# A change to a kernel

A Trainium2 kernel in raw Bass. Each change is traced through the code before it is run; then its result is given, and at the end why.

## The inputs

From the reference program:

~~~python
D_MODEL = 2048
BATCH = 1
SEQ = 512
DEPTH = 1
DEC_BATCH = 8
DEC_SEQ = 4
PAST_LEN = 4096
PAGE_SIZE = 128
MIX_WIDTH = D_MODEL
GROUP_WIDTH = MIX_WIDTH // 4
HEAD_DIM = 128
N_HEADS_GRP = GROUP_WIDTH // HEAD_DIM
CHUNK_A = 128
POOL_WINDOWS = (2, 4, 8, 16)
POOL_STATE = max(POOL_WINDOWS) - 1
MLSTM_CHUNK = 64
CONV_W = 3
D_FF = ((8 * D_MODEL // 3) + 127) // 128 * 128
N_MEM = 256
MEM_HEADS = 4
MEM_HEAD_DIM = 128
MEM_WIDTH = MEM_HEADS * MEM_HEAD_DIM
N_IN = 10 * GROUP_WIDTH + 2 * N_HEADS_GRP
EPS = 1e-6
kernel_name = 'hybrid_headgroup_decoder_step'
~~~

The reference program's inputs, by name, type and shape:

~~~text
x_prompt: float32 [1, 512, 2048]
x_sample: float32 [8, 4, 2048]
mem_prompt: float32 [1, 256, 2048]
state_pool: float32 [1, 8, 15, 512]
state_conv: float32 [1, 8, 2, 512]
state_mlstm_c: float32 [1, 8, 4, 128, 128]
state_mlstm_n: float32 [1, 8, 4, 128]
state_mlstm_m: float32 [1, 8, 4]
state_ffn_conv: float32 [1, 8, 2, 11008]
cache_mem_k: float32 [1, 8, 256, 4, 128]
cache_mem_v: float32 [1, 8, 256, 4, 128]
norm_mix: float32 [1, 2048]
w_in: float32 [1, 2048, 5128]
w_s: float32 [1, 4, 128, 128]
b_s: float32 [1, 4, 128]
w_pool: float32 [1, 4, 128, 128]
pool_scale: float32 [1, 512]
b_gate: float32 [1, 8]
mlstm_norm: float32 [1, 512]
w_dconv: float32 [1, 3, 512]
w_out: float32 [1, 2048, 2048]
mem_norm: float32 [1, 2048]
w_kv: float32 [1, 2048, 1024]
norm_cross: float32 [1, 2048]
w_q: float32 [1, 2048, 512]
w_o: float32 [1, 512, 2048]
norm_ffn: float32 [1, 2048]
w_up: float32 [1, 2048, 11008]
w_fconv: float32 [1, 3, 11008]
w_down: float32 [1, 5504, 2048]
final_norm: float32 [2048]
~~~

## The kernel

This version passes the check below. Parts that the changes do not touch are left out, as marked.

~~~python
from contextlib import ExitStack
import numpy as np
import concourse.bass as bass
from concourse import mybir
F32 = mybir.dt.float32
F32R = mybir.dt.float32r
ALU = mybir.AluOpType
ACT = mybir.ActivationFunctionType
AX = mybir.AxisListType
P = 128
D = 2048
KD = D // P
SEQ = 512
NB, NT = 8, 4
NS = NB * NT
T = SEQ + NS
TH = T // 2
H = 4
GW = H * P
NM = 256
MT = NM // P
DFF = 5504
JF = DFF // P
CH = SEQ // P
PST = 15
EPS = 1e-6
SCALE = float(P) ** -0.5
# ... lines 28 to 39 left out
U_OUT, O_OUT = U_MIX + 2 * PAN * H, O_MIX + PAN * H
U_Q, O_Q = U_OUT + 2 * KD, O_OUT + KD
U_O, O_O = U_Q + 2 * H, O_Q + H
# ... lines 43 to 56 left out
C_INV = C_PW + H
C_EPS = C_INV + (PST + 1) * H
N_CST = C_EPS + 2
V_MEM, V_MIX, V_CROSS, V_FFN, V_FIN = [KD * n for n in range(5)]
# ... lines 61 to 66 left out
ES = PST + NT
PEXT = EP + NB * ES
CP = 2 + SEQ
CS = 2 + NT
CEXT = CP + NB * CS
CV = CEXT - 2
class Index:
# ... lines 74 to 81 left out
    def mod(self, m):
        assert self.step % m == 0
        return self.const % m
    def over(self, m):
        assert self.step % m == 0
# ... lines 87 to 89 left out
class Chain:
    def __init__(self, eng, sem):
        self.eng, self.sem, self.at = eng, sem, Index(0)
    def __call__(self, ins):
        ins.then_inc(self.sem, 1)
        self.at = self.at + 1
# ... lines 96 to 98 left out
        self.at = Index(self.at.const - first * per, reg, per)
    def leave(self, times, first=0):
        used = self.at.const - (self.start - first * self.per)
        assert used == self.per, f"links in a round: {used}, not {self.per}"
        self.at = Index(self.start + times * self.per)
class Place:
    def __init__(self, at, spans):
        self.at, self.spans = at, [list(s) for s in spans]
    def take(self, name, shape, dt=F32):
        n = -(-int(np.prod(shape[1:])) * 4 // 32) * 32
        for s in self.spans:
            if s[1] - s[0] >= n:
                s[0] += n
                return self.at(name, s[0] - n, shape, dt)
        raise ValueError(f"no room for {name}")
def build(nc, ins, outs):
    ctx = ExitStack()
    with ctx:
        def sem(name):
            return ctx.enter_context(nc.semaphore(name))
        base = -(-nc.sbuf_base // 64) * 64
        def at(name, offset, shape, dt=F32):
            return nc.alloc_sbuf_tensor_at(name, shape, dt, offset=base + offset)
        ACT_B, UNIT_B = KD * T * 4, UB * P * 4
        R_X = 0
        R_AH = R_X + ACT_B
        R_AL = R_AH + ACT_B
        R_Y = R_AL + ACT_B
        R_RAW = R_Y + ACT_B
        R_WH = R_RAW + RING * UNIT_B
# ... lines 129 to 131 left out
        R_RSTD = R_VEC + -(-N_VEC * 4 // 32) * 32
        R_SQA = R_RSTD + T * 4
        R_MKV = R_SQA + T * 4
        R_FREE = R_MKV + 2 * H * NM * 4
# ... lines 136 to 139 left out
        a_lo = at("a_lo", R_AL, [P, KD, T], F32R)
        m_raw = at("m_raw", R_AL, [P, KD, NM])
        y_t = at("y_t", R_Y, [P, KD, T])
        m_hi = at("m_hi", R_Y, [P, KD, NM], F32R)
        m_lo = at("m_lo", R_Y + KD * NM * 4, [P, KD, NM], F32R)
        kc_t = at("kc_t", R_Y, [P, H, NB, NM])
        h_hi = at("h_hi", R_Y, [P, GRP, T], F32R)
        h_lo = at("h_lo", R_Y + GRP * T * 4, [P, GRP, T], F32R)
        l_hi = at("l_hi", R_AH, [P, LDN_UNITS - RING, UB * P], F32R)
        l_lo = at("l_lo", R_AL, [P, LDN_UNITS - RING, UB * P], F32R)
        w_raw = at("w_raw", R_RAW, [P, RING, UB * P])
# ... lines 151 to 155 left out
        sq_sum = at("sq_sum", R_SQA, [P, T])
        mk_t = at("mk_t", R_MKV, [P, H, NM])
        mv_t = at("mv_t", R_MKV + H * NM * 4, [P, MT, GW])
        sq_tmp = at("sq_tmp", R_SQT, [P, 2, T])
        vt_mem = at("vt_mem", R_FREE, [P, H, NM])
        rstd_m = rstd[:, 0:NM]
        assert R_FREE + H * NM * 4 <= R_SQT
        mix = Place(at, [(R_X, R_AH), (R_FREE, R_END)])
# ... lines 164 to 187 left out
        gt = Place(at, [(R_X + 3 * T * 4, R_AH)])
        gate = gt.take("gate", [P, T])
        scan_p = [gt.take(f"scan_p{n}", [H, CH, P // 2 + P]) for n in range(2)]
        scan_s = [gt.take(f"scan_s{n}", [H, NB, 2 + NT]) for n in range(2)]
# ... lines 192 to 199 left out
        q_t = at("q_t", R_FREE, [P, H, T])
        assert R_FREE + H * T * 4 <= R_END
        vc_t = at("vc_t", R_AH, [P, NB, MT, GW])
        assert NB * MT * GW * 4 + 2 * NB * NS * 4 <= ACT_B and MT * GW == H * NM
        R_O = R_AL + FREE_LO * T * 4
        o_hi = at("o_hi", R_O, [P, H, T], F32R)
        o_lo = at("o_lo", R_O + H * T * 4, [P, H, T], F32R)
        cross = Place(at, [(R_AL, R_O)])
        prob = [cross.take(f"prob{n}", [P, H, NM]) for n in range(2)]
        prob_t = [cross.take(f"prob_t{n}", [P, H * MT, P]) for n in range(2)]
        top = [cross.take(f"top{n}", [P, H]) for n in range(2)]
# ... lines 211 to 217 stand in the diff
        ext = [ffn.take(f"ext{n}", [P, CEXT]) for n in range(2)]
        cv = [ffn.take(f"cv{n}", [P, CEXT]) for n in range(2)]
        ps_out = ctx.enter_context(nc.psum_tensor("ps_out", [P, 4, 512], F32))
        ps_a = ctx.enter_context(nc.psum_tensor("ps_a", [P, 2, 512], F32))
        ps_b = ctx.enter_context(nc.psum_tensor("ps_b", [P, 2, 512], F32))
        b4, b5, b6, b7 = ps_a[:, 0, :], ps_a[:, 1, :], ps_b[:, 0, :], ps_b[:, 1, :]
# ... lines 224 to 229 stand in the diff
        half_used = sem("half_used")
        evacuated = sem("evacuated")
        cst_in = sem("cst_in")
        mem_in = [sem(f"mem_in{n}") for n in range(4)]
        x_in = [sem(f"x_in{n}") for n in range(4)]
        x_back = [sem(f"x_back{n}") for n in range(4)]
        act_hi = sem("act_hi")
        act_lo = sem("act_lo")
        sq_done = sem("sq_done")
        sq_added = sem("sq_added")
        ssq = sem("ssq")
# ... lines 241 to 287 left out
        kc_in = sem("kc_in")
        vc_in = sem("vc_in")
        pad_zero = sem("pad_zero")
        pad_ready = sem("pad_ready")
        scored = sem("scored")
        topped = sem("topped")
        exped = sem("exped")
        normed = sem("normed")
        turned = sem("turned")
        turn_a = sem("turn_a")
        turn_v = sem("turn_v")
# ... lines 299 to 304 stand in the diff
        h_prod = sem("h_prod")
        h_hi_done = sem("h_hi_done")
        h_lo_done = sem("h_lo_done")
        y_done = sem("y_done")
        y_out = sem("y_out")
        stored = sem("stored")
        dve_order = sem("dve_order")
        wall, x_d = ins["wall"], ins["x"]
        scratch = nc.dram_tensor("gate_rows", (H, 3, T), F32, kind="Internal").ap()
        K_MEM, K_MIX, K_Y, K_CROSS, K_FFN = [KD * n for n in range(5)]
        S_MEM, S_MIX, S_CROSS, S_FFN, S_FIN = range(5)
# ... lines 316 to 319 left out
        def out_view(o):
            q = o.mod(2)
            return ps_out[:, 2 * q:2 * q + 2, 0:TH]
        def out_bank(o, n):
            return ps_out[:, 2 * o.mod(2) + n, :]
# ... lines 325 to 328 left out
        def last_bank(i):
            return ps_out[:, (2 * (O_LDN % 2) + i) % 4, 0:TH]
        def half(ap, n):
            return ap[:, n * TH:(n + 1) * TH]
        def smp(ap, before):
            return ap[:, before + SEQ:before + SEQ + NB * (before + NT)].rearrange("p (b t) -> p b t", t=before + NT)
        def by_smp(ap):
            return ap.rearrange("p (b t) -> p b t", t=NT)
# ... lines 337 to 377 left out
        def _(pool):
# ... lines 379 to 382 left out
            def squares(group, n):
                if group:
                    pool.wait_ge(ssq, group)
# ... lines 386 to 394 left out
            squares(S_MEM, NM)
            squares(S_MIX, T)
            pool.wait_ge(evacuated, O_MEM + H)
            store(outs["mem_k"], mk_t[:, :, :])
            pool.wait_ge(mv_ready, MT)
            store(outs["mem_v"], mv_t[:, :, :])
# ... lines 401 to 423 left out
            def head_stores(h, i):
# ... lines 425 to 428 left out
                pool.dma_start(outs["pool_s"][h], smp(pe1, PST)[:, :, NT:NT + PST]).then_inc(pool_out, 16)
# ... lines 430 to 437 left out
                pool.dma_start(outs["conv_s"][h], smp(dx_e, 2)[:, :, NT:NT + 2]).then_inc(conv_out, 16)
# ... lines 439 to 443 left out
                pool.wait_ge(conv_out, (i + 1).times(32).value())
            head_loads(0, Index(0))
            with pool.Fori(0, H - 1) as h:
                head_stores(h, Index(0, h, 1))
                head_loads(h + 1, Index(1, h, 1))
            head_stores(H - 1, Index(H - 1))
            for n in range(4):
                pool.dma_start(x_t[:, 4 * n:4 * n + 4, :], x_d[:, 4 * n:4 * n + 4, :]).then_inc(x_back[n], 16)
# ... lines 452 to 463 stand in the diff
            squares(S_FFN, T)
            pool.wait_ge(h_lo_done, 2 * JF)
            store(outs["ffn_st"], f_state[:, :, :])
            for n in range(2):
                for k in range(KD):
                    c = (S_FIN + n) * KD + k
                    pool.wait_ge(sq_done, c + 1)
                    if k == 0:
# ... lines 472 to 483 left out
        def _(act):
            def split_hi(n):
# ... lines 486 to 491 left out
                nc.scalar.activation(split_place(n)[0], w_raw[:, s, :], ACT.Copy).then_inc(hi_ready, 1)
# ... lines 493 to 500 left out
            def rms_root(group, dst, n=T):
                act.wait_ge(ssq, group + 1)
                nc.scalar.activation(halves(dst), ps_b[:, :, 0:n // 2], ACT.Sqrt, bias=eps(),
                                     scale=1.0 / D).then_inc(root, 1)
            def act_chunks(u, src, dst, gain=None, before={}):
                for k in range(KD):
# ... lines 507 to 510 left out
                    scale = 1.0 if gain is None else vec[:, gain + k:gain + k + 1]
                    nc.scalar.activation(dst[:, k, :], src[:, k, :], ACT.Copy, scale=scale).then_inc(act_hi, 1)
# ... lines 513 to 516 left out
            for k in range(KD):
                if k % 4 == 0:
                    act.wait_ge(mem_in[k // 4], 16)
                nc.scalar.activation(m_hi[:, k, :], m_raw[:, k, :], ACT.Copy,
                                     scale=vec[:, V_MEM + k:V_MEM + k + 1]).then_inc(act_hi, 1)
                square(k, m_raw[:, k, :], NM)
# ... lines 523 to 527 left out
            for o in range(1, 8):
                splits(Index(U_MEM + 2 * o))
                if o == 1:
                    rms_root(S_MEM, rstd_m, NM)
                for k in range(done, min(done + 3, KD) if o > 1 else 0):
                    if k % 4 == 0:
                        act.wait_ge(x_in[k // 4], 16)
                    nc.scalar.activation(a_hi[:, k, :], x_t[:, k, :], ACT.Copy,
                                         scale=vec[:, V_MIX + k:V_MIX + k + 1]).then_inc(act_hi, 1)
# ... lines 537 to 540 left out
            for m in range(MT):
                nc.scalar.activation(mv_t[:, m, :], ps_a[:, m, :], ACT.Copy).then_inc(mv_ready, 1)
            rms_root(S_MIX, rstd[:, :])
            def o_or_u(j):
                act.wait_ge(evacuated, O_PRE + j + 1)
# ... lines 546 to 553 left out
            nc.scalar.activation(m_row[:, :], f_row[:, :], ACT.Exp).then_inc(f_exp, 1)
# ... lines 555 to 560 left out
            nc.scalar.activation(r3[:, 1, :], r3[:, 1, :], ACT.Exp, scale=-1.0).then_inc(g_exps, 1)
            nc.scalar.activation(r3[:, 2, :], w_row[:, :], ACT.Exp, scale=-1.0).then_inc(g_exps, 1)
            nc.scalar.activation(b_row[:, :], b_row[:, :], ACT.Exp).then_inc(g_exps, 1)
# ... lines 564 to 569 left out
            nc.scalar.activation(cols[:, :, 0:CH, :], by_tok[:, :, 0:CH, :], ACT.Copy).then_inc(g_cols, 1)
            nc.scalar.activation(cols[0:NS, :, CH, :], by_tok[0:NS, :, CH, :], ACT.Copy).then_inc(g_cols, 1)
            o_or_u(7)
            with act.Fori(0, H) as h:
# ... lines 574 to 581 left out
                nc.scalar.activation(dmat[:, :, :], dmat[:, :, :], ACT.Exp).then_inc(decayed, 1)
                nc.scalar.activation(dmat_s[:, :], dmat_s[:, :], ACT.Exp).then_inc(decayed, 1)
                slot(4)
                act.wait_ge(tok_tr, (i + 1).value())
                for c in range(CH):
                    nc.scalar.activation(k_tok[:, c, :], b4[:, P * c:P * c + P], ACT.Copy,
                                         scale=cols[:, 1, c, bass.ds(h, 1)]).then_inc(k_copied, 1)
                nc.scalar.activation(k_tok[0:NS, CH, :], b6[0:NS, 0:P], ACT.Copy,
                                     scale=cols[0:NS, 1, CH, bass.ds(h, 1)]).then_inc(k_copied, 1)
                act.wait_ge(evacuated, (i.times(PAN) + O_MIX + 4).value())
# ... lines 592 to 598 left out
                nc.scalar.activation(va_tok[:, 0:CH, :].rearrange("p c d -> p (c d)"), b4, ACT.Copy).then_inc(va_copied, 1)
                nc.scalar.activation(va_tok[0:NS, CH, :], b5[0:NS, 0:P], ACT.Copy).then_inc(va_copied, 1)
                nc.scalar.activation(q_in[:, 0:SEQ], b7, ACT.Sqrt, bias=eps(), scale=1.0 / P).then_inc(h_root, 1)
                nc.scalar.activation(q_in[:, SEQ:T], b6[:, 0:NS], ACT.Sqrt, bias=eps(), scale=1.0 / P).then_inc(h_root, 1)
# ... lines 603 to 608 left out
            def square_x(first, group, m):
                act.wait_ge(evacuated, (m + (first + 1)).value())
# ... lines 611 to 613 left out
            square_x(O_OUT, S_CROSS, Index(0))
            splits(Index(U_OUT + 2))
            square_x(O_OUT, S_CROSS, Index(1))
            with act.Fori(1, KD // 2 - 1) as m:
                for j in range(2):
                    splits(Index(U_OUT + 2 * j, m, 4))
                    square_x(O_OUT, S_CROSS, Index(j, m, 2))
            splits(Index(U_OUT + 2 * (KD - 2)))
            square_x(O_OUT, S_CROSS, Index(KD - 2))
            splits(Index(U_OUT + 2 * (KD - 1)))
            act_chunks(U_Q, x_t, a_hi, V_CROSS, before={12: lambda: square_x(O_OUT, S_CROSS, Index(KD - 1))})
            for m in range(1, H):
                splits(Index(U_Q + 2 * m))
# ... lines 627 to 654 stand in the diff
                square_x(O_O, S_FFN, Index(m))
                nc.scalar.activation(a_hi[:, m, :], x_t[:, m, :], ACT.Copy,
                                     scale=vec[:, V_FFN + m:V_FFN + m + 1]).then_inc(act_hi, 1)
            split_hi(Index(U_FFN + 2))
            split_hi(Index(U_FFN + 3))
            def hidden(u0, j, c, first):
                if not (first and j == 0):
                    splits(u0 + 4 * j)
                if first and j == 0:
# ... lines 664 to 668 left out
                nc.scalar.activation(h_hi[:, j, 0:SEQ], cv[0][:, 0:SEQ], ACT.Copy).then_inc(h_hi_done, 1)
                nc.scalar.activation(by_smp(h_hi[:, j, SEQ:T]), smp(cv[0], 2)[:, :, 0:NT], ACT.Copy).then_inc(h_hi_done, 1)
# ... lines 671 to 680 left out
            def final_root(n):
                act.wait_ge(ssq, S_FIN + n + 1)
                nc.scalar.activation(half(rstd, n), ps_b[:, n, 0:TH], ACT.Sqrt, bias=eps(), scale=1.0 / D).then_inc(root, 1)
            def final_square(i):
                n, m = divmod(i, KD)
                act.wait_ge(evacuated, O_LDN + i + 1)
# ... lines 687 to 700 left out
        def _(pe):
            def ident(n=P):
                return cst[0:n, C_ID:C_ID + n]
# ... lines 704 to 722 left out
            def free(o):
                if o.reg is not None or o.const >= 2:
                    pe.wait_ge(evacuated, (o - 1).value())
# ... lines 726 to 738 left out
            def sum_squares(group, n=T):
                pe.wait_ge(sq_added, (group + 1) * KD)
                for k in range(2):
                    m = nc.tensor.matmul(ps_b[:, k, 0:n // 2], ones(), sq_sum[:, k * n // 2:(k + 1) * n // 2],
                                         start=True, stop=True)
                m.then_inc(ssq, 1)
            def keep_warm(n):
                for _ in range(n):
                    nc.tensor.matmul(b4[:, 0:P], ident(), ones(), start=True, stop=True)
            pe.wait_ge(cst_in, 32)
            keep_warm(WARM_FIRST)
            for o in range(8):
                output(Index(O_MEM + o), Index(U_MEM + 2 * o), m_hi, m_lo, (1, NM),
                       chunk_waits(K_MEM) if o == 0 else None, (lambda: sum_squares(S_MEM, NM)) if o == 1 else None)
            output(Index(O_GATE), Index(U_GATE), a_hi, a_lo, wait_chunk=chunk_waits(K_MIX))
            pe.wait_ge(evacuated, O_MEM + 8)
            for h in range(H):
                for m in range(MT):
                    t = nc.tensor.transpose(ps_a[:, m, P * h:P * h + P], vt_mem[:, h, P * m:P * m + P], ident())
# ... lines 758 to 760 left out
            def gates_by_token():
                pe.wait_ge(g_exps, 3)
                pe.wait_ge(mv_ready, MT)
                for q, row in enumerate((a_row, b_row)):
                    for c in range(CH + 1):
                        r = P if c < CH else NS
                        n = (q * (CH + 1) + c) * H
                        t = nc.tensor.transpose(b4[0:r, n:n + H], row[:, P * c:P * c + r], ident(H))
                t.then_inc(g_tr, 1)
            def head(h, i):
# ... lines 771 to 776 left out
                pe.wait_ge(evacuated, (i.times(PAN) + O_MIX + 3).value())
                for c in range(CH):
                    nc.tensor.transpose(b4[:, P * c:P * c + P], qkv[:, 1, P * c:P * c + P], ident())
                    nc.tensor.transpose(b5[:, P * c:P * c + P], qkv[:, 2, P * c:P * c + P], ident())
                    nc.tensor.matmul(b7[:, P * c:P * c + P], qkv[:, 1, P * c:P * c + P], qkv[:, 0, P * c:P * c + P],
                                     start=True, stop=True)
                nc.tensor.transpose(b6[0:NS, 0:P], qkv[:, 1, SEQ:T], ident())
                nc.tensor.transpose(b6[0:NS, P:2 * P], qkv[:, 2, SEQ:T], ident())
                nc.tensor.matmul(b6[0:NS, 2 * P:2 * P + NS], qkv[:, 1, SEQ:T], qkv[:, 0, SEQ:T],
# ... lines 786 to 790 left out
                for c in range(CH):
                    nc.tensor.matmul(b4[:, P * c:P * c + P], k_tok[:, c, :], v_tok[:, c, :], start=True, stop=True)
                    nc.tensor.matmul(b7[:, c:c + 1], k_tok[:, c, :], ones(P, 1), start=True, stop=True)
                nc.tensor.matmul(b7[:, CH:CH + NB], k_tok[0:NS, CH, :], cst[0:NS, C_BLK:C_BLK + NB],
                                 start=True, stop=True)
                nc.tensor.matmul(b6, k_tok[0:NS, CH, :], vws[0][0:NS, :], start=True, stop=True)
                nc.tensor.matmul(b5[:, 64:64 + NS], ones(NS), dmat_s[:, :], start=True, stop=False)
                nc.tensor.matmul(b5[:, 64:64 + NS], ones(), nq[:, :], start=False, stop=True)
                for b in range(NB):
                    t0 = NT * b
                    nc.tensor.matmul(b5[:, t0:t0 + NT], c_smp[:, b, :], q_in[:, SEQ + t0:SEQ + t0 + NT],
# ... lines 802 to 812 left out
                nc.tensor.matmul(b7, ones(), den_t, start=True, stop=True)
                nc.tensor.matmul(b6, k_tok[0:NS, CH, :], vws[1][0:NS, :], start=True, stop=True).then_inc(sums, 1)
# ... lines 815 to 817 left out
                nc.tensor.matmul(b7, ones(), q_in[:, 0:SEQ], start=True, stop=True)
                nc.tensor.matmul(b6[:, 0:NS], ones(), q_in[:, SEQ:T], start=True, stop=True)
                pe.wait_ge(v_act, (i + 1).value())
                for c in range(CH):
                    nc.tensor.transpose(b4[:, P * c:P * c + P], va_t[:, P * c:P * c + P], ident())
                nc.tensor.transpose(b5[0:NS, 0:P], va_t[:, SEQ:T], ident()).then_inc(va_tr, 1)
# ... lines 824 to 832 left out
                nc.tensor.matmul(b6[:, 0:TH], wp_t[:, :], y_t[:, y_at("B", h), 0:TH], start=True, stop=True)
                nc.tensor.matmul(b7[:, 0:TH], wp_t[:, :], y_t[:, y_at("B", h), TH:T], start=True, stop=True).then_inc(mixed, 1)
# ... lines 835 to 845 left out
            output(Index(O_Q), Index(U_Q), a_hi, a_lo, wait_chunk=chunk_waits(K_CROSS))
            pe.wait_ge(a_done, H)
            pe.wait_ge(b_done, H)
            sum_squares(S_CROSS)
            for m in range(1, H):
                output(Index(O_Q + m), Index(U_Q + 2 * m), a_hi, a_lo)
            pe.wait_ge(evacuated, O_Q + H - 1)
            def scores(i):
# ... lines 854 to 907 stand in the diff
                blocks(Index(O_O + m), Index(U_O + m // 2), [(a + c, c, c == 0, c == H - 1, c == H - 1) for c in range(H)],
                       o_hi, o_lo, (2, TH))
            output(Index(O_FFN), Index(U_FFN), a_hi, a_lo, wait_chunk=chunk_waits(K_FFN))
            sum_squares(S_FFN)
            def hidden_waits(c0):
                def wait(c):
                    pe.wait_ge(h_hi_done, (c0 + c + 1).times(2).value())
                    pe.wait_ge(h_lo_done, (c0 + c + 1).times(2).value())
# ... lines 916 to 955 left out
            def final_sum(n):
                pe.wait_ge(sq_added, (S_FIN + n + 1) * KD)
                nc.tensor.matmul(ps_b[:, n, 0:TH], ones(), half(sq_sum, n), start=True, stop=True).then_inc(ssq, 1)
            keep_warm(WARM_LAST)
            for i in range(4):
                pe.wait_ge(evacuated, O_LDN - 1 + i // 2)
# ... lines 962 to 964 left out
            for i in range(4, 2 * KD):
                pe.wait_ge(evacuated, O_LDN + i - 3)
# ... lines 967 to 971 left out
        def _(dve):
            tt, ts, stt = nc.vector.tensor_tensor, nc.vector.tensor_scalar, nc.vector.scalar_tensor_tensor
            copy = nc.vector.tensor_copy
            link = Chain(dve, dve_order)
            def splits(u, n=2):
                for k in range(2, n + 2):
# ... lines 978 to 982 left out
                    tt(lo, w_raw[:, s, :], hi, ALU.subtract).then_inc(lo_ready, 1)
            def chunk_lo(count, dst, src, hi, gain=None):
                dve.wait_ge(act_hi, count + 1)
                if gain is None:
                    tt(dst, src, hi, ALU.subtract).then_inc(act_lo, 1)
                else:
                    stt(dst, src, vec[:, gain:gain + 1], hi, ALU.mult, ALU.subtract).then_inc(act_lo, 1)
            def inv_root(group, r):
                dve.wait_ge(root, group + 1)
                nc.vector.reciprocal(r, r).then_inc(rstd_ready, 1)
# ... lines 993 to 995 left out
            def evac(o, u, dst):
                summed(u)
                tt(halves(dst), out_view(o), halves(rstd[:, :]), ALU.mult).then_inc(evacuated, 1)
            def evac_ext(o, u, dst, before):
# ... lines 1000 to 1002 left out
                tt(smp(dst, before)[:, :, before:before + NT], by_smp(out_bank(o, 1)[:, SEQ - TH:TH]),
                   by_smp(rstd[:, SEQ:T]), ALU.mult).then_inc(evacuated, 1)
                dve.wait_ge(evacuated, (o + 1).value())
            def add_to_x(o, m):
                tt(halves(x_t[:, m, :]), out_view(o), halves(x_t[:, m, :]), ALU.add).then_inc(evacuated, 1)
            def conv3(dst, src, taps):
                n = CEXT - 2
                link(ts(dst[:, 0:n], src[:, 0:n], taps(0), None, ALU.mult))
# ... lines 1011 to 1020 left out
            def mem_out(o):
                summed(Index(U_MEM + 2 * o + 1))
                dst = mk_t[:, o, :] if o < H else vt_mem[:, o - H, :]
                tt(dst, out_bank(Index(o), 0)[:, 0:NM], rstd_m, ALU.mult).then_inc(evacuated, 1)
# ... lines 1025 to 1037 left out
            def scan(bufs, pad, shifts, op):
                a, b = bufs
                for s in shifts:
                    n = a.shape[2]
                    link(tt(b[:, :, pad:n], a[:, :, pad:n], a[:, :, pad - s:n - s], op))
                    a, b = b, a
                return a[:, :, pad:n]
# ... lines 1045 to 1047 left out
            def gates_1():
                dve.wait_ge(mv_ready, MT)
# ... lines 1050 to 1053 left out
                dve.wait_ge(evacuated, O_GATE + 1)
                link(ts(gate[:, :], gate[:, :], vec[:, V_BG:V_BG + 1], None, ALU.add))
                link(copy(b_row[:, :], gate[32:32 + H, :]))
                stt(f_row[:, :], b_row[:, :], -1.0, b_row[:, :], ALU.mult, ALU.min).then_inc(f_ready, 1)
                dve.wait_ge(f_exp, 1)
                ts(m_row[:, :], m_row[:, :], 1.0, None, ALU.add).then_inc(f_exp1, 1)
            def gates_2():
                dve.wait_ge(f_log, 1)
                lp, ls = scan_p[0][:, :, P // 2:], scan_s[0][:, :, 2:]
                stt(lp, by_chunk(b_row[:, 0:SEQ]), 0.0, by_chunk(w_row[:, 0:SEQ]), ALU.min, ALU.subtract)
                link(stt(ls, by_smp(b_row[:, SEQ:T]), 0.0, by_smp(w_row[:, SEQ:T]), ALU.min, ALU.subtract))
                bp = scan(scan_p, P // 2, SHIFTS_P, ALU.add)
                bs = scan(scan_s, 2, SHIFTS_S, ALU.add)
                copy(by_chunk(b_row[:, 0:SEQ]), bp)
                link(copy(by_smp(b_row[:, SEQ:T]), bs))
                link(tt(a_row[:, :], gate[0:H, :], b_row[:, :], ALU.subtract))
            def gates_3():
# ... lines 1071 to 1074 left out
                copy(scan_p[0][:, :, P // 2:], by_chunk(a_row[:, 0:SEQ]))
                link(copy(scan_s[0][:, :, 2:], by_smp(a_row[:, SEQ:T])))
# ... lines 1077 to 1079 left out
                for c in range(CH):
                    t1 = P * c + P
                    link(ts(m_row[:, P * c:t1], top_p[:, c, :], m_prev[:, c:c + 1], None, ALU.max))
# ... lines 1083 to 1085 left out
                link(tt(by_smp(m_row[:, SEQ:T]), top_s, ms_in[:, :].unsqueeze(2).broadcast_to([H, NB, NT]), ALU.max))
            def gates_4():
                m_p, m_s = by_chunk(m_row[:, 0:SEQ]), by_smp(m_row[:, SEQ:T])
                ts(r3[:, 0, :], m_row[:, :], -1.0, None, ALU.mult)
                tt(by_chunk(r3[:, 1, 0:SEQ]), m_p, m_prev[:, :].unsqueeze(2).broadcast_to([H, CH, P]), ALU.subtract)
                tt(by_smp(r3[:, 1, SEQ:T]), m_s, ms_in[:, :].unsqueeze(2).broadcast_to([H, NB, NT]), ALU.subtract)
                link(tt(w_row[:, :], b_row[:, :], m_row[:, :], ALU.add))
                tt(by_chunk(b_row[:, 0:SEQ]), by_chunk(a_row[:, 0:SEQ]), m_p[:, :, P - 1:P].broadcast_to([H, CH, P]),
                   ALU.subtract)
                tt(by_smp(b_row[:, SEQ:T]), by_smp(a_row[:, SEQ:T]), m_s[:, :, NT - 1:NT].broadcast_to([H, NB, NT]),
                   ALU.subtract).then_inc(g_rows, 1)
# ... lines 1097 to 1113 left out
            def head(h, i, last=False):
# ... lines 1115 to 1124 left out
                stt(halves(qkv[:, 1, :]), out_view(o_(1)), SCALE, halves(rstd[:, :]), ALU.mult, ALU.mult)\
                    .then_inc(evacuated, 1)
                splits(u_(2))
                evac(o_(2), u_(2) + 1, qkv[:, 2, :])
                dve.wait_ge(evacuated, (o_(2) + 1).value())
                dve.wait_ge(rows_in, (i + 1).times(16).value())
                link(tt(q_in[:, :], qkv[:, 0, :], rows[:, 1, :], ALU.mult))
                tt(by_smp(nq[:, :]), by_smp(q_in[:, SEQ:T]),
                   n_smp[:, h, :].unsqueeze(2).broadcast_to([P, NB, NT]), ALU.mult)
                for c in range(CH):
                    ts(dmat[:, c, :], rows[:, 0, P * c:P * c + P], cols[:, 0, c, bass.ds(h, 1)], 0.0, ALU.add, ALU.min)
                ts(dmat_s[:, :], rows[0:NS, 0, SEQ:T], cols[0:NS, 0, CH, bass.ds(h, 1)], 0.0, ALU.add, ALU.min)\
# ... lines 1137 to 1141 left out
                copy(v_tok[:, 0:CH, :].rearrange("p c d -> p (c d)"), b5)
                dve.wait_ge(decayed, (i + 1).times(2).value())
                link(tt(dmat[:, :, :].rearrange("p c t -> p (c t)"), b7, dmat[:, :, :].rearrange("p c t -> p (c t)"),
                        ALU.mult))
                tt(dmat[:, :, :], dmat[:, :, :], cst[:, C_TRI:C_TRI + P].unsqueeze(1).broadcast_to([P, CH, P]), ALU.mult)
                dve.wait_ge(k_copied, (i + 1).times(CH + 1).value())
                copy(v_tok[0:NS, CH, :], b6[0:NS, P:2 * P])
                link(tt(dmat_s[:, :], b6[0:NS, 2 * P:2 * P + NS], dmat_s[:, :], ALU.mult))
                tt(dmat_s[:, :], dmat_s[:, :], cst[0:NS, C_STRI:C_STRI + NS], ALU.mult)
                for k in range(2):
                    blk = cst[0:NS, C_BLK + 4 * k:C_BLK + 4 * k + 4]
                    m = tt(vws[k][0:NS, :].rearrange("p (b d) -> p b d", d=P),
                           v_tok[0:NS, CH, :].unsqueeze(1).broadcast_to([NS, 4, P]),
                           blk.unsqueeze(2).broadcast_to([NS, 4, P]), ALU.mult)
# ... lines 1156 to 1161 left out
                t_p, t_s = qkv[:, 1, 0:PST + SEQ], rows[:, 0, 0:NB * (PST + NT)].rearrange("p (b t) -> p b t", b=NB)
# ... lines 1163 to 1165 left out
                link(stt(t_s[:, :, 3:], e_s[:, :, 1:PST + NT - 2], fac[1], e_s[:, :, 3:], ALU.mult, ALU.add))
                stt(e_p[:, 7:], t_p[:, 3:PST + SEQ - 4], fac[2], t_p[:, 7:], ALU.mult, ALU.add)
                link(stt(e_s[:, :, 7:], t_s[:, :, 3:PST + NT - 4], fac[2], t_s[:, :, 7:], ALU.mult, ALU.add))
                stt(y_b[:, 0:SEQ], e_p[:, 7:PST + SEQ - 8], fac[3], e_p[:, PST:], ALU.mult, ALU.add)
                link(stt(by_smp(y_b[:, SEQ:T]), e_s[:, :, 7:PST + NT - 8], fac[3], e_s[:, :, PST:], ALU.mult, ALU.add))
                inv = cst[:, bass.ds(h * (PST + 1) + C_INV, PST)]
                link(tt(y_b[:, 0:PST], y_b[:, 0:PST], inv, ALU.mult))
                tt(y_b[:, 0:PST], y_b[:, 0:PST], pe1[:, PST:2 * PST], ALU.subtract)
                stt(y_b[:, PST:SEQ], y_b[:, PST:SEQ], col(cst, C_PW), pe1[:, 2 * PST:PST + SEQ], ALU.mult, ALU.subtract)
                stt(by_smp(y_b[:, SEQ:T]), by_smp(y_b[:, SEQ:T]), col(cst, C_PW), smp(pe1, PST)[:, :, PST:],
                    ALU.mult, ALU.subtract).then_inc(pooled, 1)
                splits(u_(5))
                dve.wait_ge(updates, (i + 1).value())
                copy(state[:, 0, 0:P], b4[:, 0:P])
                link(copy(state[:, 0, P:P + 1], b7[:, 0:1]))
                for c in range(1, CH):
                    dec = rows[:, 1, P * c + P - 1:P * c + P]
                    stt(state[:, c, 0:P], state[:, c - 1, 0:P], dec, b4[:, P * c:P * c + P], ALU.mult, ALU.add)
                    link(stt(state[:, c, P:P + 1], state[:, c - 1, P:P + 1], dec, b7[:, c:c + 1], ALU.mult, ALU.add))
                for b in range(NB // 2):
                    dec = rows[:, 1, SEQ + NT * b + NT - 1:SEQ + NT * b + NT]
                    stt(c_smp[:, b, :], c_smp[:, b, :], dec, b6[:, P * b:P * b + P], ALU.mult, ALU.add)
                n_new = n_smp[:, h, :]
                link(tt(n_new, n_new, by_smp(rows[:, 1, SEQ:T])[:, :, NT - 1], ALU.mult))
                tt(n_new, b7[:, CH:CH + NB], n_new, ALU.add)
                copy(den_t[:, 0:P], dmat[:, 0, :])
# ... lines 1192 to 1199 left out
                stt(q_in[:, 0:SEQ], b7, -1.0, rows[:, 2, 0:SEQ], ALU.mult, ALU.max)
                link(stt(q_in[:, SEQ:T], b5[:, 64:64 + NS], -1.0, rows[:, 2, SEQ:T], ALU.mult, ALU.max))
                tt(q_in[:, 0:SEQ], b7, q_in[:, 0:SEQ], ALU.max)
                link(tt(q_in[:, SEQ:T], b5[:, 64:64 + NS], q_in[:, SEQ:T], ALU.max))
                link(nc.vector.reciprocal(q_in[:, :], q_in[:, :]))
                tt(h_t[:, 0:SEQ], b4, q_in[:, 0:SEQ], ALU.mult)
                tt(h_t[:, SEQ:T], b5[:, 0:NS], q_in[:, SEQ:T], ALU.mult).then_inc(h_ready, 1)
                for b in range(NB // 2, NB):
                    dec = rows[:, 1, SEQ + NT * b + NT - 1:SEQ + NT * b + NT]
                    m = stt(c_smp[:, b, :], c_smp[:, b, :], dec, b6[:, P * (b - 4):P * (b - 4) + P], ALU.mult, ALU.add)
# ... lines 1210 to 1214 left out
                link(tt(smp(dx_e, 2)[:, :, 2:], smp(dx_e, 2)[:, :, 2:], by_smp(y_d[:, SEQ:T]), ALU.mult))
# ... lines 1216 to 1219 left out
                link(nc.vector.reciprocal(q_in[:, :], q_in[:, :]))
# ... lines 1221 to 1229 left out
                dve.wait_ge(evacuated, (o_(7) + 1).value())
                tt(y_d[:, 0:SEQ], y_d[:, 0:SEQ], dcv[:, 0:SEQ], ALU.mult)
                tt(by_smp(y_d[:, SEQ:T]), by_smp(y_d[:, SEQ:T]), smp(dcv, 2)[:, :, 0:NT], ALU.mult).then_inc(d_done, 1)
# ... lines 1233 to 1242 left out
                ts(halves(y_b), ps_b[:, :, 0:TH], col(vec, V_PS), None, ALU.mult).then_inc(b_done, 1)
# ... lines 1244 to 1273 left out
                chunk_lo(K_CROSS + k, a_lo[:, k, :], x_t[:, k, :], a_hi[:, k, :], V_CROSS + k)
            out_proj(Index(KD - 1), split=False)
            splits(Index(U_Q), 1)
            for k in range(12, KD):
                chunk_lo(K_CROSS + k, a_lo[:, k, :], x_t[:, k, :], a_hi[:, k, :], V_CROSS + k)
            splits(Index(U_Q + 1), 1)
            inv_root(S_CROSS, rstd[:, :])
            for m in range(H):
                if m:
# ... lines 1283 to 1321 stand in the diff
                if m % 2 == 0:
                    splits(Index(U_O + m // 2), 1)
                dve.wait_ge(half_used, 2 * U_O + m + 1)
                add_to_x(Index(O_O + m), m)
                if 0 < m <= FREE_LO:
                    ffn_lo(m - 1)
            for k in range(FREE_LO, KD):
                ffn_lo(k)
            splits(Index(U_FFN))
# ... lines 1331 to 1334 left out
            def hidden(u0, o0, j, c, first):
                for k in range(2):
# ... lines 1337 to 1339 left out
                    ts(smp(ext[k], 2)[:, :, 0:2], f_state[:, n, 0:2 * NB].rearrange("p (b t) -> p b t", t=2), 1.0, None,
# ... lines 1341 to 1347 left out
                    ts(f_state[:, n, 0:2 * NB].rearrange("p (b t) -> p b t", t=2), smp(ext[k], 2)[:, :, NT:NT + 2], 1.0, None,
                       ALU.mult)
                    link(ts(f_state[:, n, 2 * NB:2 * NB + 2], ext[k][:, SEQ:SEQ + 2], 1.0, None, ALU.mult))
# ... lines 1351 to 1353 left out
                tt(h_lo[:, j, 0:SEQ], cv[0][:, 0:SEQ], h_hi[:, j, 0:SEQ], ALU.subtract).then_inc(h_lo_done, 1)
                tt(by_smp(h_lo[:, j, SEQ:T]), smp(cv[0], 2)[:, :, 0:NT], by_smp(h_hi[:, j, SEQ:T]), ALU.subtract)\
# ... lines 1356 to 1370 left out
            def final_scale(n):
                dve.wait_ge(root, S_FIN + n + 1)
                nc.vector.reciprocal(half(rstd, n), half(rstd, n)).then_inc(rstd_ready, 1)
# ... lines 1374 to 1378 left out
            for i in range(2 * KD):
# ... lines 1380 to 1384 left out
                tt(x, last_bank(i), x, ALU.add).then_inc(evacuated, 1)
# ... lines 1386 to 1394 left out
def weight_units(i):
# ... lines 1396 to 1402 left out
    at = 0
# ... lines 1404 to 1426 left out
    for c0 in range(0, JF, GRP):
# ... lines 1428 to 1435 left out
        else:
            for m in range(0, KD, 2):
                two = np.concatenate([cols(rows, P * m), cols(rows, P * m + P)])
                put(two.reshape(1, 2 * n, P, P).transpose(0, 2, 1, 3).reshape(1, P, 2 * n * P))
    assert at == N_UNITS
    return out
def constants():
# ... lines 1443 to 1446 left out
    for b in range(NB):
        s = slice(NT * b, NT * b + NT)
        c[s, C_STRI + NT * b:C_STRI + NT * b + NT] = np.triu(np.ones((NT, NT)))
# ... lines 1450 to 1464 left out
    for at, name in ((V_MEM, "mem_norm"), (V_MIX, "norm_mix"), (V_CROSS, "norm_cross"), (V_FFN, "norm_ffn")):
# ... lines 1466 to 1473 left out
def laid_out(i):
# ... lines 1475 to 1478 left out
    for b in range(NB):
        s = slice(NT * b, NT * b + NT)
        w_s_smp[:, s, s] = w_s[:, 0:NT, 0:NT].transpose(0, 2, 1)
    kc = i["cache_mem_k"][0].transpose(3, 2, 0, 1)
    vc = i["cache_mem_v"][0].reshape(NB, MT, P, GW).transpose(2, 0, 1, 3)
# ... lines 1484 to 1487 left out
    return {
# ... lines 1489 to 1496 left out
        "b_s": np.concatenate([np.tile(b_s, (1, CH)), np.tile(b_s[:, 0:NT], (1, NB))], axis=1),
# ... lines 1498 to 1542 left out
~~~

## The check

Each version is built for the chip and then run in the instruction-level simulator with its race detector on. The run must end, and the outputs must be finite and agree with the reference within bounds. A version can fail by a data race, a semaphore race, a deadlock, NaN or inf, wrong values, a read of memory that it has not written, or a refusal by the build. The simulator fills memory that was never written with NaN and refuses most reads of bytes that still belong to an earlier tile.

## Change 1, to the kernel above

~~~diff
--- before.py
+++ after.py
@@ -211,7 +211,15 @@
         neg_top = [cross.take(f"neg_top{n}", [P, H]) for n in range(2)]
         p_sum = [cross.take(f"p_sum{n}", [P, H]) for n in range(2)]
         p_inv = [cross.take(f"p_inv{n}", [P, H]) for n in range(2)]
-        q_pad = [at("q_pad0", R_AL - 2 * NB * NS * 4, [P, 2, NB, NS]), at("q_pad1", R_RAW - 2 * NB * NS * 4, [P, 2, NB, NS])]
+        R_PAD = [R_SQA, R_RAW - 2 * NB * NS * 4]
+        assert 2 * NB * NS * 4 <= T * 4
+        q_pad = [at(f"q_pad{k}", R_PAD[k], [P, 2, NB, NS]) for k in range(2)]
+        q_diag = [at(f"q_diag{h}", R_PAD[h // 2] + h % 2 * NB * NS * 4, [P, NB, NS + NT]) for h in range(H)]
+        s_mem = Place(at, [(R_Y, R_Y + NB * H * NM * 4)])
+        p_pad = s_mem.take("p_pad", [P, MT * H, NB * (NS + NT)])
+        prob_s = s_mem.take("prob_s", [P, NM])
+        o_tok = s_mem.take("o_tok", [P, P])
+        s_top, s_neg, s_sum, s_inv = [s_mem.take(f"s_{n}", [P, 1]) for n in ("top", "neg", "sum", "inv")]
         ffn = Place(at, [(R_MKV, R_END)])
         f_state = ffn.take("f_state", [P, 2 * JF, 2 * NB + 2])
         f_taps = ffn.take("f_taps", [P, 2 * JF, 3])
@@ -224,6 +232,8 @@
         last_q = (O_Q + H - 1) % 2
         ps_score = [ps_a, ps_out[:, 2 * (1 - last_q):2 * (1 - last_q) + 2, :]]
         ps_value = [ps_out[:, 2 * last_q + n, :].rearrange("p (h t) -> p h t", h=H) for n in range(2)]
+        ps_sscore = ps_out[:, 2 * last_q + 1, 0:NM]
+        ps_sturn, ps_svalue, ps_sflip = ps_a[:, 0, 0:MT * P], ps_a[:, 1, 0:P], ps_a[:, 1, P:2 * P]
         landed = [sem(f"landed{n}") for n in range(RING)]
         hi_ready = sem("hi_ready")
         lo_ready = sem("lo_ready")
@@ -299,6 +309,18 @@
         attended = sem("attended")
         o_hi_done = sem("o_hi_done")
         o_lo_done = sem("o_lo_done")
+        s_scored = sem("s_scored")
+        s_topped = sem("s_topped")
+        s_exped = sem("s_exped")
+        s_normed = sem("s_normed")
+        s_turned = sem("s_turned")
+        p_zero = sem("p_zero")
+        s_padded = sem("s_padded")
+        s_attended = sem("s_attended")
+        s_copied = sem("s_copied")
+        s_flipped = sem("s_flipped")
+        s_hi_done = sem("s_hi_done")
+        s_lo_done = sem("s_lo_done")
         fs_in = sem("fs_in")
         g_conv = sem("g_conv")
         g_silu = sem("g_silu")
@@ -452,12 +474,15 @@
             pool.wait_ge(act_lo, K_CROSS)
             pool.wait_ge(act_hi, K_CROSS)
             pool.dma_start(kc_t[:, :, :, :], ins["k_cache"]).then_inc(kc_in, 16)
+            nc.gpsimd.memset(q_pad[1][:, :, :, :], 0.0).then_inc(pad_zero, 1)
             squares(S_CROSS, T)
+            pool.wait_ge(ssq, S_CROSS + 1)
+            nc.gpsimd.memset(q_pad[0][:, :, :, :], 0.0).then_inc(pad_zero, 1)
             pool.wait_ge(half_used, 2 * U_O)
-            for pad in q_pad:
-                nc.gpsimd.memset(pad[:, :, :, :], 0.0).then_inc(pad_zero, 1)
             pool.dma_start(vc_t[:, :, :, :], ins["v_cache"]).then_inc(vc_in, 16)
-            pool.wait_ge(attended, CH + 1)
+            pool.wait_ge(s_scored, 1)
+            nc.gpsimd.memset(p_pad[:, :, :], 0.0).then_inc(p_zero, 1)
+            pool.wait_ge(attended, CH)
             pool.wait_ge(stored, 32)
             pool.dma_start(f_state[:, :, 0:2 * NB], ins["ffn_st"]).then_inc(fs_in, 16)
             pool.dma_start(f_taps[:, :, :], ins["w_fconv"]).then_inc(fs_in, 16)
@@ -627,28 +652,37 @@
                 if m == 1:
                     rms_root(S_CROSS, rstd[:, :])
             def exps(i):
-                r = P if i < CH else NS
                 act.wait_ge(topped, i + 1)
                 if i >= 2:
                     act.wait_ge(turned, i - 1)
                 for h in range(H):
-                    nc.scalar.activation(prob[i % 2][0:r, h, :], ps_score[i % 2][0:r, h // 2, h % 2 * NM:(h % 2 + 1) * NM],
-                                         ACT.Exp, bias=neg_top[i % 2][0:r, h:h + 1], scale=SCALE,
-                                         accum_out=p_sum[i % 2][0:r, h:h + 1]).then_inc(exped, 1)
+                    nc.scalar.activation(prob[i % 2][:, h, :], ps_score[i % 2][:, h // 2, h % 2 * NM:(h % 2 + 1) * NM],
+                                         ACT.Exp, bias=neg_top[i % 2][:, h:h + 1], scale=SCALE,
+                                         accum_out=p_sum[i % 2][:, h:h + 1]).then_inc(exped, 1)
+            def exps_s():
+                act.wait_ge(s_topped, 1)
+                nc.scalar.activation(prob_s[:, :], ps_sscore, ACT.Exp, bias=s_neg[:, :], scale=SCALE,
+                                     accum_out=s_sum[:, :]).then_inc(s_exped, 1)
             exps(0)
             exps(1)
-            for i in range(CH + 1):
-                r = P if i < CH else NS
+            for i in range(CH):
                 act.wait_ge(turned, i + 1)
                 if i >= 2:
                     act.wait_ge(attended, i - 1)
-                nc.scalar.activation(prob_t[i % 2][:, 0:4, 0:r], b6.rearrange("p (n t) -> p n t", n=4)[:, :, 0:r],
+                nc.scalar.activation(prob_t[i % 2][:, 0:4, :], b6.rearrange("p (n t) -> p n t", n=4),
                                      ACT.Copy).then_inc(turn_a, 1)
-                if i + 2 <= CH:
+                if i == 0:
+                    exps_s()
+                if i + 2 < CH:
                     exps(i + 2)
+                if i == CH - 1:
+                    act.wait_ge(s_attended, 1)
+                    nc.scalar.activation(o_tok[:, :], ps_svalue, ACT.Copy).then_inc(s_copied, 1)
                 act.wait_ge(attended, i + 1)
-                nc.scalar.activation(o_hi[:, :, P * i:P * i + r], ps_value[i % 2][:, :, 0:r],
-                                     ACT.Copy).then_inc(o_hi_done, 1)
+                nc.scalar.activation(o_hi[:, :, P * i:P * i + P], ps_value[i % 2], ACT.Copy).then_inc(o_hi_done, 1)
+            act.wait_ge(s_flipped, 1)
+            nc.scalar.activation(o_hi[:, :, SEQ:T], ps_sflip.rearrange("p (h t) -> p h t", h=H), ACT.Copy)\
+                .then_inc(s_hi_done, 1)
             for m in range(KD):
                 if m % 2 == 0:
                     splits(Index(U_O + m // 2), 1)
@@ -854,54 +888,70 @@
                 bank = ps_score[i % 2]
                 if i >= 2:
                     pe.wait_ge(exped, H * (i - 1))
-                if i < CH:
+                for h in range(H):
+                    if i == 0 and h == H - 1:
+                        pe.wait_ge(evacuated, O_Q + H)
+                    m = nc.tensor.matmul(bank[:, h // 2, h % 2 * NM:(h % 2 + 1) * NM], q_t[:, h, P * i:P * i + P],
+                                         mk_t[:, h, :], start=True, stop=True)
+                m.then_inc(scored, 1)
+            def scores_s():
+                pe.wait_ge(pad_ready, 1)
+                pe.wait_ge(kc_in, 16)
+                for b in range(NB):
                     for h in range(H):
-                        if i == 0 and h == H - 1:
-                            pe.wait_ge(evacuated, O_Q + H)
-                        m = nc.tensor.matmul(bank[:, h // 2, h % 2 * NM:(h % 2 + 1) * NM], q_t[:, h, P * i:P * i + P],
-                                             mk_t[:, h, :], start=True, stop=True)
-                else:
-                    pe.wait_ge(pad_ready, 1)
-                    pe.wait_ge(kc_in, 16)
-                    for h in range(H):
-                        for b in range(NB):
-                            m = nc.tensor.matmul(bank[0:NS, h // 2, h % 2 * NM:(h % 2 + 1) * NM], q_pad[h // 2][:, h % 2, b, :],
-                                                 kc_t[:, h, b, :], start=b == 0, stop=b == NB - 1)
-                m.then_inc(scored, 1)
+                        m = nc.tensor.matmul(ps_sscore[NS * h:NS * h + NS, :], q_pad[h // 2][:, h % 2, b, :],
+                                             kc_t[:, h, b, :], start=b == 0, stop=b == NB - 1)
+                m.then_inc(s_scored, 1)
+            def turn_s():
+                pe.wait_ge(s_normed, 1)
+                for m in range(MT):
+                    t = nc.tensor.transpose(ps_sturn[:, P * m:P * m + P], prob_s[:, P * m:P * m + P], ident())
+                t.then_inc(s_turned, 1)
+            def value_s():
+                pe.wait_ge(s_padded, 1)
+                pe.wait_ge(vc_in, 16)
+                for b in range(NB):
+                    for m in range(MT):
+                        for h in range(H):
+                            v = nc.tensor.matmul(ps_svalue[NS * h:NS * h + NS, :],
+                                                 p_pad[:, m * H + h, NS * b:NS * b + NS], vc_t[:, b, m, P * h:P * h + P],
+                                                 start=b == 0 and m == 0, stop=b == NB - 1 and m == MT - 1)
+                v.then_inc(s_attended, 1)
             scores(0)
             scores(1)
-            for i in range(CH + 1):
-                r = P if i < CH else NS
+            scores_s()
+            for i in range(CH):
                 pe.wait_ge(normed, i + 1)
                 for h in range(H):
                     for m in range(MT):
                         n = h * MT + m
-                        t = nc.tensor.transpose(ps_b[:, n // 4, n % 4 * P:n % 4 * P + r],
-                                                prob[i % 2][0:r, h, P * m:P * m + P], ident(r))
+                        t = nc.tensor.transpose(ps_b[:, n // 4, n % 4 * P:n % 4 * P + P],
+                                                prob[i % 2][:, h, P * m:P * m + P], ident())
                 t.then_inc(turned, 1)
-                if i + 2 <= CH:
+                if i + 2 < CH:
                     scores(i + 2)
+                if i == CH - 1:
+                    value_s()
                 pe.wait_ge(turn_a, i + 1)
                 pe.wait_ge(turn_v, i + 1)
+                if i == 1:
+                    pe.wait_ge(s_exped, 1)
                 if i >= 2:
                     pe.wait_ge(o_lo_done, i - 1)
                 value = ps_value[i % 2]
-                if i < CH:
-                    for h in range(H):
-                        for m in range(MT):
-                            v = nc.tensor.matmul(value[:, h, :], mv_t[:, m, P * h:P * h + P],
-                                                 prob_t[i % 2][:, h * MT + m, :], start=m == 0, stop=m == MT - 1)
-                else:
-                    pe.wait_ge(vc_in, 16)
-                    for h in range(H):
-                        for b in range(NB):
-                            for m in range(MT):
-                                v = nc.tensor.matmul(value[:, h, NT * b:NT * b + NT], vc_t[:, b, m, P * h:P * h + P],
-                                                     prob_t[i % 2][:, h * MT + m, NT * b:NT * b + NT],
-                                                     start=m == 0, stop=m == MT - 1)
+                for h in range(H):
+                    for m in range(MT):
+                        v = nc.tensor.matmul(value[:, h, :], mv_t[:, m, P * h:P * h + P],
+                                             prob_t[i % 2][:, h * MT + m, :], start=m == 0, stop=m == MT - 1)
                 v.then_inc(attended, 1)
-            pe.wait_ge(o_hi_done, CH + 1)
-            pe.wait_ge(o_lo_done, CH + 1)
+                if i == CH - 2:
+                    turn_s()
+            pe.wait_ge(s_copied, 1)
+            nc.tensor.transpose(ps_sflip, o_tok[:, :], ident()).then_inc(s_flipped, 1)
+            pe.wait_ge(o_hi_done, CH)
+            pe.wait_ge(o_lo_done, CH)
+            pe.wait_ge(s_hi_done, 1)
+            pe.wait_ge(s_lo_done, 1)
             for m in range(KD):
                 free(Index(O_O + m))
                 a = 4 * (m % 2)
@@ -1283,39 +1333,50 @@
                     splits(Index(U_Q + 2 * m))
                 evac(Index(O_Q + m), Index(U_Q + 2 * m + 1), q_t[:, m, :])
             def tops(i):
-                r = P if i < CH else NS
                 dve.wait_ge(scored, i + 1)
-                link(nc.vector.tensor_reduce(top[i % 2][0:r, :], ps_score[i % 2][0:r, :, :].rearrange("p a (h m) -> p (a h) m", m=NM),
+                link(nc.vector.tensor_reduce(top[i % 2][:, :], ps_score[i % 2].rearrange("p a (h m) -> p (a h) m", m=NM),
                                              AX.X, ALU.max))
-                ts(neg_top[i % 2][0:r, :], top[i % 2][0:r, :], -SCALE, None, ALU.mult).then_inc(topped, 1)
+                ts(neg_top[i % 2][:, :], top[i % 2][:, :], -SCALE, None, ALU.mult).then_inc(topped, 1)
             def over_sum(i):
-                r = P if i < CH else NS
                 dve.wait_ge(exped, H * (i + 1))
-                link(nc.vector.reciprocal(p_inv[i % 2][0:r, :], p_sum[i % 2][0:r, :]))
-                tt(prob[i % 2][0:r, :, :], prob[i % 2][0:r, :, :], p_inv[i % 2][0:r, :].unsqueeze(2).broadcast_to([r, H, NM]),
+                link(nc.vector.reciprocal(p_inv[i % 2][:, :], p_sum[i % 2][:, :]))
+                tt(prob[i % 2][:, :, :], prob[i % 2][:, :, :], p_inv[i % 2][:, :].unsqueeze(2).broadcast_to([P, H, NM]),
                    ALU.mult).then_inc(normed, 1)
             dve.wait_ge(evacuated, O_Q + H)
+            dve.wait_ge(pad_zero, 2)
+            for h in range(H):
+                m = copy(q_diag[h][:, :, 0:NT], by_smp(q_t[:, h, SEQ:T]))
+            m.then_inc(pad_ready, 1)
             tops(0)
             tops(1)
             over_sum(0)
-            dve.wait_ge(pad_zero, 2)
-            for b in range(NB):
-                for k in range(2):
-                    m = copy(q_pad[k][:, :, b, NT * b:NT * b + NT], q_t[:, 2 * k:2 * k + 2, SEQ + NT * b:SEQ + NT * b + NT])
-            m.then_inc(pad_ready, 1)
-            for i in range(CH + 1):
-                r = P if i < CH else NS
+            dve.wait_ge(s_scored, 1)
+            link(nc.vector.tensor_reduce(s_top[:, :], ps_sscore, AX.X, ALU.max))
+            ts(s_neg[:, :], s_top[:, :], -SCALE, None, ALU.mult).then_inc(s_topped, 1)
+            for i in range(CH):
                 dve.wait_ge(turned, i + 1)
                 if i >= 2:
                     dve.wait_ge(attended, i - 1)
-                copy(prob_t[i % 2][:, 4:8, 0:r], b7.rearrange("p (n t) -> p n t", n=4)[:, :, 0:r]).then_inc(turn_v, 1)
-                if i + 1 <= CH:
+                copy(prob_t[i % 2][:, 4:8, :], b7.rearrange("p (n t) -> p n t", n=4)).then_inc(turn_v, 1)
+                if i + 1 < CH:
                     over_sum(i + 1)
-                if i + 2 <= CH:
+                if i == 1:
+                    dve.wait_ge(s_exped, 1)
+                    link(nc.vector.reciprocal(s_inv[:, :], s_sum[:, :]))
+                    ts(prob_s[:, :], prob_s[:, :], s_inv[:, :], None, ALU.mult).then_inc(s_normed, 1)
+                if i + 2 < CH:
                     tops(i + 2)
                 dve.wait_ge(o_hi_done, i + 1)
-                tt(o_lo[:, :, P * i:P * i + r], ps_value[i % 2][:, :, 0:r], o_hi[:, :, P * i:P * i + r], ALU.subtract)\
+                tt(o_lo[:, :, P * i:P * i + P], ps_value[i % 2], o_hi[:, :, P * i:P * i + P], ALU.subtract)\
                     .then_inc(o_lo_done, 1)
+                if i == CH - 2:
+                    dve.wait_ge(s_turned, 1)
+                    dve.wait_ge(p_zero, 1)
+                    copy(p_pad[:, :, :].rearrange("p n (b x) -> p n b x", x=NS + NT)[:, :, :, 0:NT],
+                         ps_sturn.rearrange("p (n b t) -> p n b t", b=NB, t=NT)).then_inc(s_padded, 1)
+            dve.wait_ge(s_hi_done, 1)
+            tt(o_lo[:, :, SEQ:T], ps_sflip.rearrange("p (h t) -> p h t", h=H), o_hi[:, :, SEQ:T], ALU.subtract)\
+                .then_inc(s_lo_done, 1)
             def ffn_lo(k):
                 chunk_lo(K_FFN + k, a_lo[:, k, :], x_t[:, k, :], a_hi[:, k, :], V_FFN + k)
             for m in range(KD):
~~~

### Trace

**1. Hunks.**
- Buffers: `q_pad[0]` moves to `R_SQA`, where `sq_sum` lives. `q_diag`, `p_pad`, `prob_s`, `o_tok` and `s_*` are new views, and the last group lies over `kc_t`.
- PSUM: `ps_sscore` is bank 2·last_q+1. `ps_sturn` is `ps_a` bank 0; `ps_svalue` and `ps_sflip` are `ps_a` bank 1.
- Twelve semaphores are added, each expected to reach 1.
- Pool: both pad memsets move earlier, a `p_pad` memset is new, and the `attended` wait drops to CH=4.
- ACT: loops run to CH; `exps_s`, the `o_tok` copy and the sample `o_hi` copy are new.
- PE: `scores_s`, `turn_s`, `value_s` and the flip replace pass 4.
- DVE: diagonal copies, sample max, scale, `p_pad` copy and sample `o_lo`.

**2. Diagonal layout.** `q_diag[h]` has rows of 36, so element (b,t) is at flat 36b+t = 32b+(4b+t). In `q_pad[k][:, h % 2, b, :]` that is column 4b+t, as wanted. The last written index is 36·7+3 = 255, inside the 256 floats of one half. The declared 1152 bytes of `q_diag[3]` run 128 bytes past `R_RAW`, but no printed access reaches them; `q_diag[1]` ends at 1024+1152 = 2176 = T·4. `p_pad` slice `NS * b` sees only diagonal b: block b+1 begins at 32b+4b+36, past the slice, and block b-1 ends before 32b for b ≤ 7.

**3. Space.** `kc_t` is 4·8·256·4 = 32768 bytes and `ACT_B` is 16·544·4 = 34816, so `q_pad1` at `R_RAW`-2048 begins exactly at the end of `kc_t`. `s_mem` uses 9216+1024+512+4·32 = 10880 bytes of the 32768. `vc_t` ends before `R_AL`.

**4. Does the early `q_pad1` memset hit live `y_t`?** Its tail is chunk 15. Pool waits `act_lo` and `act_hi` at K_CROSS=64 or whatever the constant list gives: `KD * n` with K_CROSS at n=3 gives 48, so 48. Both engines have then split all sixteen `y_t` chunks. `kc_t` overlays the rest of `y_t` under the same waits. No hazard.

**5. `q_pad0` over `sq_sum`.** `squares(S_CROSS, T)` fills `sq_sum`; PE's two matmuls read it and the last increments `ssq`. The Trainium skill's TensorE page states that matmuls complete in program order, so `pool.wait_ge(ssq, S_CROSS + 1)` covers both. The next writer, `squares(S_FFN, T)`, follows `pool.wait_ge(s_scored, 1)`, after PE's last read of the pads. Both directions are ordered.

**6. Pads to PE.** DVE waits `pad_zero` 2, makes four copies, and the last increments `pad_ready`. The vector queue is strict FIFO. The `q_t` source is covered by `evacuated, O_Q + H`. PE waits `pad_ready` and `kc_in` 16 before `scores_s`. Pool reaches the second memset without needing anything from attention, so this start does not block.

**7. Sample scores.** Output rows 32h..32h+31 for h=0..3 start at 0/32/64/96. Are four interleaved groups with `start=b == 0` in one bank destructive? The Trainium skill's PSUM page makes the clear apply per bank × 32-partition quadrant, and says groups in different quadrants are independent. Each group owns one quadrant and has M=32, so partials survive. Both operands begin at partition 0 with K=128: a single row tile, hence no row-tile collision. Head h uses `q_pad[h // 2]` half h%2 and `kc_t[:, h, b, :]`, matching. All 128 rows of `ps_sscore` get written.

**8. Bank 2·last_q+1.** The last Q result there was evacuated before `scores(0)` finished. DVE reduces it, the link is followed by `s_topped`, then ACT reads it and raises `s_exped`; the readers are sequential. Value(1) writes this bank only after `pe.wait_ge(s_exped, 1)`. Value(0) uses the neighbouring bank.

**9. Overlay on `kc_t`.** `s_top` is written after `s_scored`; `prob_s` after `s_topped`; `p_pad` memset after `s_scored`; `o_tok` after `s_attended`. Every one follows the last `kc_t` read.

**10. First trips.** PE: scores 0, 1, sample. DVE: tops(0), tops(1), over_sum(0) at exped 4, then `s_scored`, `s_topped`. PE i=0: normed 1, transposes, scores(2) at exped 4. ACT i=0: turned 1, turn_a, exps_s, exps(2) at topped 3, which DVE supplies after over_sum(1) at exped 8. PE value(0) needs turn_a/turn_v 1 only. DVE then waits `o_hi_done` 1, which ACT gives after attended 1. No cycle.

**11. Trip 1.** DVE: turned 2, over_sum(2) at exped 12 (exps(2) ran in trip 0), s_exped, linked reciprocal, scale, `s_normed`, tops(3). PE: scores(3) at exped 8. ACT: exps(3) at topped 4. Progress holds.

**12. Trip 2.** PE waits normed 3, which implies exped 12 and tops(2), so `ps_a` has no remaining reader. scores(4) no longer exists. After value(2), `turn_s` writes `ps_a` bank 0. DVE waits o_hi_done 3, s_turned and p_zero, then copies. Transposed column 32h+4b+t of block m is n=m·4+h, the index `p_pad[:, m * H + h, ...]` uses.

**13. Trip 3.** PE: normed 4, transposes into `ps_b` (free by turn_a/turn_v 3), `value_s` after `s_padded` and `vc_in`. ACT raises turn_a 4 before it waits `s_attended`, and DVE raises turn_v 4 after turned 4 and attended 2. PE then runs value(3) with o_lo_done 2. No mutual wait. `ps_svalue` groups again own a quadrant each, starting at b=0, m=0.

**14. Flip.** PE waits `s_copied`, so ACT has finished reading bank 1 before `ps_sflip` is written there. Column 32h+4b+t gives head h, token 4b+t, fitting `o_hi[:, :, SEQ:T]`. ACT reads first, then DVE after `s_hi_done`; PE waits `s_lo_done` before projecting. The two readers never overlap.

**15. Removed waits.** Pool's `attended` CH frees `mk_t` and `mv_t`: `f_state` and `f_taps` take about 7.2 KB of 8192, and value(3) is the last reader. The `vc_t` reads are not under it, but ACT's `a_hi` writes come after its own `s_attended` wait. DVE's `a_lo` writes over `prob_t` follow o_hi_done 4, hence attended 4. The first O_O output takes `ps_score[1]`, whose exps(3) precede normed 4; the second takes the value banks, covered by `o_hi_done` and `o_lo_done` at CH.

**16. Operand rules.** `ts` with a [P,1] scalar, DVE copies with one PSUM input, and fp32 writes are legal. GpSimd touches SBUF only. Whether the builder has an extra restriction on fp32 matmul outputs starting at partition 96 is not visible; the stated positions 0/32/64/96 allow it.

**17. Forecast.** No fault was found. The riskiest new access is `q_pad[0]` over `sq_sum`, closed by `pool.wait_ge(ssq, S_CROSS + 1)` and `pool.wait_ge(s_scored, 1)`; next come the interleaved quadrant groups, kept apart by `NS * h`. The version is expected to pass, with residual risk in the builder's handling of column tiles.

Verdict before the run: it passes the check (chance of passing: 84 in 100).

### Result

The version read memory that it had not written, or went out of bounds.

~~~text
RuntimeError: Attempt to read data for sbuf tensor q_pad0_122 (id: 79) accessed memory that's potentially conflicting with
  - q_diag0_124 (line 121, 
~~~

## Trying a fix

The message refuses a read through `q_pad0` (suffix 122, id 79) of bytes claimed by `q_diag0` (suffix 124); line 121, the `return` of `at`, belongs to `q_diag0`, and the text is cut after it. Pool zeroes `q_pad[0]`, DVE writes the samples through the separate allocation `q_diag[0]`, then `scores_s` reads `q_pad[h // 2]`. Right offsets and `pad_ready` do not make two tensors one. The `q_diag` allocation and the copies into it set this off; `q_diag[1]` to `q_diag[3]` repeat the slip. Writes must go through `q_pad` itself. A head has 256 floats there, but eight rows of 36 need 288, so seven rows form one view and block 7 is elements 252 to 255. Enlarging the pads would overrun `sq_sum` or `kc_t`. `p_pad` is already written and read under one name.

~~~diff
--- before.py
+++ after.py
@@ -215,5 +215,4 @@
         assert 2 * NB * NS * 4 <= T * 4
         q_pad = [at(f"q_pad{k}", R_PAD[k], [P, 2, NB, NS]) for k in range(2)]
-        q_diag = [at(f"q_diag{h}", R_PAD[h // 2] + h % 2 * NB * NS * 4, [P, NB, NS + NT]) for h in range(H)]
         s_mem = Place(at, [(R_Y, R_Y + NB * H * NM * 4)])
         p_pad = s_mem.take("p_pad", [P, MT * H, NB * (NS + NT)])
@@ -1346,5 +1345,8 @@
             dve.wait_ge(pad_zero, 2)
             for h in range(H):
-                m = copy(q_diag[h][:, :, 0:NT], by_smp(q_t[:, h, SEQ:T]))
+                flat = q_pad[h // 2][:, h % 2, :, :].rearrange("p b t -> p (b t)")
+                copy(flat[:, 0:(NB - 1) * (NS + NT)].rearrange("p (b x) -> p b x", x=NS + NT)[:, :, 0:NT],
+                     by_smp(q_t[:, h, SEQ:T])[:, 0:NB - 1, :])
+                m = copy(q_pad[h // 2][:, h % 2, NB - 1, NS - NT:NS], q_t[:, h, T - NT:T])
             m.then_inc(pad_ready, 1)
             tops(0)
~~~

Zeros, samples and matmul reads now all use the two `q_pad` tensors. Each head's first copy places blocks 0 to 6 at 36b+t; the second fills 252 to 255. Eight vector copies replace four, and the last still raises `pad_ready` once, so no count changes. The 2048-byte pads keep their places. The split view should build like the kernel's other merged views. Residual risk lies in later accesses that the early stop hid: quadrant groups, the `kc_t` overlays and the PSUM handoffs. Chance of passing: 77 in 100.

The patched version passed the check.

The pass confirms that writing the samples through `q_pad` removes the refusal, and that no later access fails in the simulator; the patched version was not run on a chip. It only quiets the check: places, values and waits stay as they were. It gives up part of the saving in copies, eight in place of the change's four. `q_diag[1]` to `q_diag[3]` were mended in the same patch, so no run tested them alone.

## Why change 1 failed

The deciding rule is that the simulator refuses most reads through one tensor of bytes last written through another. It rests on the message, together with the check's words about bytes that still belong to an earlier tile. Before the change both the memset and the copies wrote through `q_pad[k]`, the tensor that PE reads, so the question did not arise.

On a chip only addresses count, and the code orders memset, copies and matmuls by `pad_zero` and `pad_ready`. Only the checker objects to this pair (the failing version on a chip: not run).

The trace in hindsight. Step 2 proved that element 36b+t of `q_diag[h]` is the wanted element of `q_pad[k][:, h % 2, b, :]`, and step 6 proved the order. Both treated the two names as one buffer. Neither asked under which name the bytes were last written when PE reads them, although both allocations stood in print at the same `R_PAD` offsets.

Another overlay that the trace examined, `s_mem` over `kc_t`, is different: `p_pad`, `prob_s` and `o_tok` are each written and read under their own names.

Step 4 also wavers over `K_CROSS`, offering 64 before 48. The printed list `KD * n` gives 48 for n = 3. Step 15 says that the `vc_t` reads are not under Pool's wait for `attended` at CH. They are: PE issues `value_s()` before value(3), whose last matmul raises `attended` to 4, and matmuls complete in program order. The slip hides no fault. Step 17 placed the remaining risk in column tiles; the patched version keeps them and passes.

To carry over. When a change adds a second tensor at the address of an existing one, list for each read the name under which those bytes were last written. Matching addresses and correct semaphores do not satisfy this simulator for most reads if the write and the read go through different tensors.
